# A change to a kernel

A Trainium2 kernel in raw Bass. Each change is traced through the code before it is run; then its result is given, and at the end why.

## The inputs

From the reference program:

~~~python
D_MODEL = 1024
BATCH = 1
SEQ = 512
DEPTH = 1
GRID_W = 64
CTX_LEN = 256
N_MIXERS = 4
N_MOD = 6
EPS = 1e-6
FFN_HIDDEN = -(-8 * D_MODEL // (3 * 256)) * 256
GLA_HEADS = 4
GLA_QK = D_MODEL // 2
GLA_VD = D_MODEL
GLA_DK = GLA_QK // GLA_HEADS
GLA_DV = GLA_VD // GLA_HEADS
GLA_RANK = 16
GLA_GATE_NORM = 16.0
GLA_CHUNK = 64
GLA_IN = 2 * GLA_QK + GLA_VD + D_MODEL + 2 * GLA_RANK
HY_SHORT = 3
HY_BANDS = 16
HY_EMB = 1 + 2 * HY_BANDS
HY_FILTER_DIM = 64
HY_DECAY_TARGET = 1e-2
HY_FAST_DECAY = 0.3
HY_SLOW_DECAY = 1.5
ML_HEADS = 4
ML_INNER = 2 * D_MODEL
ML_DH = ML_INNER // ML_HEADS
ML_BLOCK = 4
ML_NBLOCKS = ML_INNER // ML_BLOCK
ML_CONV = 3
ML_CHUNK = 64
S5_GROUP = 16
S5_GROUPS = D_MODEL // S5_GROUP
S5_STATE = 64
S5_DT_MIN = 1e-3
S5_DT_MAX = 1e-1
N_GLA = (DEPTH + 3) // N_MIXERS
N_HY = (DEPTH + 2) // N_MIXERS
N_ML = (DEPTH + 1) // N_MIXERS
N_S5 = DEPTH // N_MIXERS
MIX_WIDTH = D_MODEL
POOL_WIDTH = MIX_WIDTH // 2
POOL_WINDOWS = (2, 4, 8, 16)
RET_HEADS = 4
def setup_inputs(seed=0):
    out = dict(first_inputs(seed))
    for name, value in second_inputs(seed + 1).items():
        if name != "x":
            out[name + "_2"] = value
    return out
def setup_inputs(seed=0):
    import zlib
    import numpy as np
    out = dict(_drawn_inputs(seed))
    spreads = {}
    factors = {'gla_norm_g': 5.065,
     'ffn1_norm_2': 3.046,
     'pool_scale_2': 2.761,
     'ret_norm_2': 4.333,
     'ffn2_norm_2': 3.824}
    for name, (base, spread) in spreads.items():
        noise = np.random.default_rng([zlib.crc32(name.encode()), seed]).standard_normal(out[name].shape)
        drawn = base * np.exp(spread * noise) if base else spread * noise
        out[name] = jnp.asarray(drawn.astype(out[name].dtype))
    for name, factor in factors.items():
        out[name] = (out[name] * factor).astype(out[name].dtype)
    return out
~~~

## The kernel

This version passes the check below. Parts that the changes do not touch are left out, as marked.

~~~python
from contextlib import ExitStack, contextmanager
import numpy as np
import concourse.bass as bass
from concourse import mybir
ALU = mybir.AluOpType
ACT = mybir.ActivationFunctionType
F32 = mybir.dt.float32
F32R = mybir.dt.float32r
U32 = mybir.dt.uint32
P = 128
D = 1024
T = 512
TC = 256
KD = D // P
F = 2816
KF = F // P
UC = 256
CPU = UC // P
UNIT = KD * UC
EPS = 1e-6
# ... lines 21 to 28 left out
PAIRS = T // P
# ... lines 30 to 35 left out
for _name, _w in (("c", 2 * KD), ("mod_b", 6 * KD), ("norm_g", 4 * KD), ("b_gate", 2 * HG), ("gla_g", 2),
                  ("ffn1_g", KD), ("mix_g", KD), ("pool_scale", 4), ("ret_g", 4), ("ffn2_g", KD),
                  ("final_g", KD)):
    COLS[_name] = _n
# ... lines 40 to 46 stand in the diff
class Counts:
    def __init__(self, eng):
        self.eng, self.n, self.i, self.per = eng, {}, None, {}
    def expect(self, sem, more=1):
        self.n[sem] = self.n.get(sem, 0) + more
    def has(self, sem):
        return self.n.get(sem, 0) > 0
    def now(self, sem, back=0):
        value = self.n.get(sem, 0) - back
        assert value > 0, str(sem)
        if self.i is not None and self.per.get(sem, 0):
            value = self.i * self.per[sem] + value
        return value
    def next(self, sem, more=1):
        self.expect(sem, more)
        return self.now(sem)
    def upto(self, sem, value):
        self.n[sem] = max(value, self.n.get(sem, 0))
        return self.now(sem)
# ... lines 66 to 72 left out
        for sem, n in self.n.items():
# ... lines 74 to 77 left out
def build(nc, a):
    with ExitStack() as ctx:
        sems = {}
        def sem(name):
            if name not in sems:
                sems[name] = ctx.enter_context(nc.semaphore(name))
            return sems[name]
        top = [256]
        def place(name, shape, dtype=F32, at=None):
            size = int(np.prod(shape[1:])) * 4
            if at is None:
                at = top[0]
                top[0] += (size + 31) // 32 * 32
            assert at + size <= nc.sbuf_usable_end, (name, at, size)
            return nc.alloc_sbuf_tensor_at(name, shape, dtype, offset=at)
# ... lines 93 to 96 left out
        KB = 1024
        base = nc.sbuf_base
        top[0] = (base + 31) // 32 * 32
        w_raw = [place(f"w_raw{s}", [P, KD, UC]) for s in range(2)]
        w_hi = [place(f"w_hi{s}", [P, KD, UC], F32R) for s in range(2)]
        w_lo = [place(f"w_lo{s}", [P, KD, UC], F32R) for s in range(2)]
# ... lines 103 to 105 left out
        xT = place("xT", [P, KD, T])
        mod_raw = [place(f"mod_raw{s}", [P, 4, KD // 2, P], F32, x_at + 8 * KB * s) for s in range(2)]
        act_at = here(32 * KB)
        a_hi = place("a_hi", [P, KD, T], F32R, act_at)
        a_lo = place("a_lo", [P, KD, T], F32R, act_at + 16 * KB)
        y_ffn = place("y_ffn", [P, KD, T], F32, act_at)
        big = here(88 * KB)
# ... lines 113 to 120 stand in the diff
        vc = [place(f"vc{s}", [P, 2, DV], F32, big + (12 + 2 * s) * KB) for s in range(2)]
        qT = place("qT", [P, HG, T], F32, big + 16 * KB)
        v = place("v", [P, PAIRS, D], F32, big + 24 * KB)
# ... lines 124 to 126 left out
        wg_hi = place("wg_hi", [P, D], F32R, big + 32 * KB)
        small_raw = place("small_raw", [P, 2, D], F32, big + 48 * KB)
        wg = place("wg", [P, D], F32R, big + 36 * KB)
        G = place("G", [P, 2 * HG, T], F32, big + 40 * KB)
        Gc = place("Gc", [P, 2 * HG, TC], F32, big + 56 * KB)
        key_tok = [place(f"key_tok{d}", [P, PAIRS, DK], F32, big + (60 + 2 * d) * KB) for d in range(2)]
        s_in = place("s_in", [P, 2, PAIRS, DV], F32, big + 8 * KB)
        hc_hi = place("hc_hi", [P, KD, TC], F32R, big + 64 * KB)
        hc_lo = place("hc_lo", [P, KD, TC], F32R, big + 72 * KB)
# ... lines 136 to 155 left out
        tmp = [place(f"tmp{s}", [P, T]) for s in range(4)]
        col4 = place("col4", [P, 16])
        root4 = place("root4", [P, 16])
        power = place("power", [P, 16])
        dec_k = [place(x, [P, T], F32, top[0] + 2 * j * KB) for j, x in enumerate(("qd0", "kd0", "ke0"))]
        u_state = place("u_state", [P, 2, 3, DV], F32, top[0])
        here(6 * KB)
        sq_sum, sq_pool = dec_k[0], dec_k[2]
        e_mid = [[tmp[d], place(f"e_mid{d}", [P, T], F32, big + (56 + 2 * d) * KB)] for d in range(2)]
        st = tmp[2]
        ret_q, ret_k, ret_p = ([tmp[j], dec_k[i]] for i, j in enumerate((0, 1, 3)))
# ... lines 167 to 172 stand in the diff
        end16 = place("end16", [P, HG])
        sc = place("sc", [P, KD, 2])
        ident = place("ident", [P, P])
# ... lines 176 to 181 left out
        bank = [ctx.enter_context(nc.psum_tensor(f"bank{b}", [P, T], F32)) for b in range(8)]
        ready = [sem(f"bank_ready{b}") for b in range(8)]
        free = [sem(f"bank_free{b}") for b in range(8)]
        raw_loaded = [sem(f"raw_loaded{s}") for s in range(2)]
        hi_done = [sem(f"weight_hi_done{s}") for s in range(2)]
        lo_done = [sem(f"weight_lo_done{s}") for s in range(2)]
        unit_used = [sem(f"unit_used{s}") for s in range(2)]
# ... lines 189 to 199 stand in the diff
        sq_streamed, sq_stream_used = sem("square_streamed"), sem("square_stream_used")
        y_gained, y_terms, y_mixed = sem("y_gained"), sem("y_terms_summed"), sem("y_times_x_done")
        streamed_sum = sem("streamed_square_summed")
        var_done, root_done, diag_done = sem("mean_square_done"), sem("inverse_root_done"), sem("diagonal_done")
        y_squared, sum_step = sem("y_squared"), sem("square_sum_step")
        y_scaled, x_added = sem("y_scaled"), sem("x_added")
        scaled, norm_hi, norm_lo = sem("norm_scaled"), sem("norm_hi_done"), sem("norm_lo_done")
# ... lines 207 to 214 left out
        act_step, dve_step = sem("act_step"), sem("dve_step")
# ... lines 216 to 229 left out
        sums_ready, roots_ready = sem("square_sums_ready"), sem("roots_spread")
# ... lines 231 to 240 left out
        def col(name, j=0, n=1):
            return cols[:, COLS[name] + j:COLS[name] + j + n]
        def flat(t):
            return t[:].rearrange("p a b -> p (a b)")
        def spread(ap, axis, shape):
            return ap.unsqueeze(axis).to_broadcast(shape)
        block = ctx.enter_context(nc.Block())
        @block.sync
        def _(sp):
            cnt = Counts(sp)
            sp.dma_start(cols[:], a["cols"]).then_inc(cols_loaded, 16)
            sp.dma_start(ident[:], a["ident"]).then_inc(consts_loaded, 16)
            def load(s, src, width=UNIT):
                sp.wait_ge(hi_done[s], cnt.next(hi_done[s]))
                sp.wait_ge(lo_done[s], cnt.next(lo_done[s]))
                sp.dma_start(flat(w_raw[s])[:, 0:width], src).then_inc(raw_loaded[s], 16)
            def load_parts(q0, q1):
                for q in range(q0, min(q1, MOD_PARTS)):
                    g, half = q // 2, q % 2
                    if q >= 2:
                        sp.wait_ge(mod_used, q - 1)
# ... lines 262 to 283 stand in the diff
            sp.dma_start(xT[:], a["x_fm"]).then_inc(x_again, 16)
            for m in range(4):
                load(m % 2, a["gla_out"][m])
            def ffn(w_in, w_out):
                both = {x[s]: 1 for x in (hi_done, lo_done) for s in range(2)}
                for n in range(3):
                    load(n % 2, w_in[n])
                with cnt.loop(F // UC - 2, both) as i:
                    for n in (3, 4):
                        load(n % 2, w_in[bass.ds(i * 2 + n, 1)].rearrange("u p w -> p (u w)"))
                load(1, w_in[2 * F // UC - 1])
                with cnt.loop(D // UC, {x: 2 for x in both}) as i:
                    for j, (k0, k1) in enumerate(OUT_PARTS):
                        src = w_out[bass.ds(i, 1), :, k0 * UC:k1 * UC].rearrange("u p w -> p (u w)")
                        load(j % 2, src, (k1 - k0) * UC)
            ffn(a["ffn0_in"], a["ffn0_out"])
            ffn(a["ffn1_in"], a["ffn1_out"])
            for n in range(10):
                load(n % 2, a["mix_in"][n])
                if n == 1:
                    sp.wait_ge(pair_out[1], 6)
                    for dst, name in ((trig, "trig"), (decay, "decay"), (pool_w, "pool_w"), (pool_n, "pool_n")):
                        sp.dma_start(dst[:], a[name]).then_inc(mix_loaded, 16)
# ... lines 307 to 314 left out
        def _(pool):
# ... lines 316 to 358 left out
            def pooling(g):
# ... lines 360 to 362 left out
                s, turn = 1, 0
                while s < w:
# ... lines 365 to 368 left out
                    cur, s, turn = nxt, 2 * s, 1 - turn
# ... lines 370 to 383 left out
        def _(pe):
            cnt = Counts(pe)
            filled = [False] * 8
            def take(b):
                if filled[b]:
                    pe.wait_ge(free[b], cnt.next(free[b]))
                filled[b] = True
            def mm(out, lhs, rhs, first, last):
                return pe.matmul(out, lhs, rhs, start=first, stop=last, skip_group_check=True)
            def mm3(out, lhs, rhs, first, last):
                mm(out, lhs[0], rhs[0], first, False)
                mm(out, lhs[0], rhs[1], False, False)
                return mm(out, lhs[1], rhs[0], False, last)
            def weights(s, k, c):
                return w_hi[s][:, k, c * P:(c + 1) * P], w_lo[s][:, k, c * P:(c + 1) * P]
            def mod_map(g):
                pe.wait_ge(mod_used, 2 * g + 2)
                for j in range(4):
                    m = mm(bank[7][:, 4 * g + j:4 * g + j + 1], mod_sum[g % 2][:, j * P:(j + 1) * P], ones[:, 0:1], True, True)
                m.then_inc(mod_mapped, 1)
            def unit(s, banks, acts, by_chunk=None, says=None, roots_to=None):
                pe.wait_ge(lo_done[s], cnt.next(lo_done[s]))
                for b in banks:
                    take(b)
                order = [(k, c) for k in range(KD) for c in range(CPU)] if by_chunk else \
                        [(k, c) for c in range(CPU) for k in range(KD)]
                for k, c in order:
                    if by_chunk is norm_lo and c == 0:
                        pe.wait_ge(norm_lo, cnt.next(norm_lo))
                    if by_chunk is mixed_lo and c == 0 and k == KD - HR:
                        for h in range(HR):
                            broadcast(4 + h, T, tmp[h])
                    if by_chunk is mixed_lo and c == 0 and k >= KD - HR:
                        pe.wait_ge(mixed_lo, cnt.upto(mixed_lo, k + 1))
                    m = mm3(bank[banks[c]][:], weights(s, k, c), (acts[0][:, k], acts[1][:, k]), k == 0, k == KD - 1)
                    if k == KD - 1:
                        m.then_inc(says or ready[banks[c]], 1)
                    if roots_to is not None and order.index((k, c)) == KD - 1:
                        broadcast(roots_to, T, tmp[3], roots_spread)
            def token_sums(b, col0, src, n, first, last):
                for j in range(n // P):
                    m = mm(bank[b][:, col0 + j:col0 + j + 1], src[:, j * P:(j + 1) * P], ones[:, 0:1], first and j == 0, last)
                return m
            def broadcast(b, n, diag, says=roots_ready):
                pe.wait_ge(diag_done, cnt.next(diag_done))
                mm(bank[b][:, 0:n], ones[:], diag[:, 0:n], True, True).then_inc(says, 1)
            def stats_summed(b):
                token_sums(b, 0, sq_sum, T, True, True).then_inc(sums_ready, 1)
# ... lines 432 to 490 stand in the diff
                for part, c0, n in ((0, 0, T), (1, T, TC)):
                    x = 3 + 2 * part + i % 2
                    take(x)
                    filled[x] = False
                    if i >= 2:
                        pe.wait_ge(log_gate, cnt.upto(log_gate, 2 * (i - 2) + part + 1))
                    if part and i % 2 == 0 and i >= 4:
                        pe.wait_ge(ctx_tok, cnt.upto(ctx_tok, (i - 2) // 2))
# ... lines 499 to 508 stand in the diff
                for j in range(4):
                    m = pe.transpose(bank[5][:, j * P:(j + 1) * P], dec_k[0][:, j * P:(j + 1) * P], ident[:])
                m.then_inc(ctx_keys_ready, 1)
            def v_unit(h):
# ... lines 513 to 519 left out
                pe.wait_ge(lo_done[s], cnt.next(lo_done[s]))
                for b, tiles, parts in ((0, (0, 1), (a_hi, a_lo)), (1, (2, 3), (a_hi, a_lo)), (2, (0, 1), (hc_hi, hc_lo))):
                    take(b)
# ... lines 523 to 530 left out
                    m.then_inc(ready[b], 1)
# ... lines 532 to 624 left out
            for n in range(4):
                s, banks = n % 2, ((2, 3), (0, 1))[n % 2]
# ... lines 627 to 735 left out
            for n in range(6):
                banks = ((0, 1), (2, 3))[n % 2]
# ... lines 738 to 828 left out
            ret_sums_of(3).then_inc(sums_ready, 1)
            pe.wait_ge(ret_o, cnt.upto(ret_o, HR))
            pe.wait_ge(gate_silu, cnt.next(gate_silu, CPU))
            base = [cnt.n.get(pair_out[j], 0) for j in range(2)]
            for n in range(4):
                for b in range(4):
                    filled[b] = False
                if n >= 2:
                    pe.wait_ge(pair_out[n % 2], cnt.upto(pair_out[n % 2], base[n % 2] + 1))
                unit(n % 2, ((0, 1), (2, 3))[n % 2], (m_hi, m_lo), mixed_lo if n == 0 else None, mix_out)
            for j in range(2):
                pe.wait_ge(pair_out[j], cnt.upto(pair_out[j], base[j] + 2))
            for b in range(4):
                filled[b] = False
            ffn(unroll=True)
            x_summed()
        @block.scalar
        def _(act):
            cnt = Counts(act)
# ... lines 848 to 863 stand in the diff
                    else:
                        ins = nc.scalar.activation(dst[:, m], tmp[m % 2][:, 0:n], ACT.Identity, bias=shift(m))
                    ins.then_inc(norm_hi, 1)
            def copy_out(b, dst, s=None):
                act.wait_ge(ready[b], cnt.next(ready[b]))
# ... lines 869 to 895 stand in the diff
            def gate_logs(i):
                g = GATE_ORDER[i]
                parts = [(part, tmp[2 * part + i % 2][:, 0:n]) for part, n in ((0, T), (1, TC))]
                for part, t in parts:
                    b = 3 + 2 * part + i % 2
                    act.wait_ge(gates_ready, cnt.next(gates_ready))
                    if i >= 2:
                        act.wait_ge(log_gate, cnt.upto(log_gate, 2 * (i - 2) + part + 1))
                    nc.scalar.activation(t, bank[b][:, 0:t.shape[-1]], ACT.Abs, bias=col("b_gate", g)).then_inc(abs_done, 1)
                    cnt.expect(abs_done)
                for part, t in parts:
                    act.wait_ge(abs_done, cnt.now(abs_done, 1 - part))
                    nc.scalar.activation(t, t, ACT.Exp, scale=-1.0).then_inc(act_step, 1)
                    cnt.expect(act_step)
                for part, t in parts:
                    act.wait_ge(act_step, cnt.now(act_step, 1 - part))
                    nc.scalar.activation(t, t, ACT.Ln, bias=one[:, 0:1]).then_inc(ln_done, 1)
            def context_decays(h):
                act.wait_ge(ctx_end, cnt.upto(ctx_end, h + 1))
                act.wait_ge(scanned, cnt.upto(scanned, 2 * (2 * h + 2)))
                nc.scalar.activation(dec_k[0][:, 0:TC], Gc[:, h], ACT.Exp, scale=-1.0 / GATE_NORM,
                                     bias=end16[:, h:h + 1]).then_inc(ctx_exp, 1)
                nc.scalar.activation(dec_k[0][:, TC + 1:2 * TC], Gc[:, HG + h, 0:TC - 1], ACT.Exp,
                                     scale=1.0 / GATE_NORM).then_inc(ctx_exp, 1)
            def middle_decays(h):
                for d in range(2):
                    e = e_mid[d][h % 2]
                    act.wait_ge(mid_sub, 2 * h + d + 1)
                    nc.scalar.activation(G[:, d * HG + h], e[:], ACT.Exp, scale=-1.0 / GATE_NORM).then_inc(mid_exp, 1)
# ... lines 925 to 935 stand in the diff
            copy_out(0, qT[:, 0])
            copy_out(1, qT[:, 1])
            split_hi(0)
# ... lines 939 to 943 left out
            split_hi(1)
            for h in range(HG):
                act.wait_ge(ctx_keys_ready, cnt.next(ctx_keys_ready))
                if h:
                    act.wait_ge(ctx_state_ready, cnt.upto(ctx_state_ready, h))
                nc.scalar.activation(dec_k[1][:], bank[5][:], ACT.Copy).then_inc(ctx_tok, 1)
# ... lines 950 to 1166 left out
        def _(dve):
            cnt = Counts(dve)
            V = nc.vector
            def split_lo(s):
                dve.wait_ge(hi_done[s], cnt.next(hi_done[s]))
                V.tensor_tensor(flat(w_lo[s]), flat(w_raw[s]), flat(w_hi[s]).bitcast(F32), ALU.subtract).then_inc(lo_done[s], 1)
            def mod_parts(q0, q1):
                for q in range(q0, q1):
                    g, half = q // 2, q % 2
                    total = mod_sum[g % 2][:].rearrange("p (j o) -> p j o", o=P)
                    if g >= 2 and half == 0:
                        dve.wait_ge(mod_mapped, g - 1)
                    dve.wait_ge(mod_loaded[half], cnt.next(mod_loaded[half], 16))
                    for k in range(KD // 2):
                        w, x = mod_raw[half][:, :, k], sc[:, half * (KD // 2) + k, 0:1]
                        done = mod_step if k < KD // 2 - 1 else mod_used
                        if half == 0 and k == 0:
                            V.tensor_scalar(total, w, x, None, ALU.mult).then_inc(done, 1)
                        else:
                            if k:
                                dve.wait_ge(mod_step, cnt.now(mod_step))
                            else:
                                dve.wait_ge(mod_used, cnt.now(mod_used))
                            V.scalar_tensor_tensor(total, w, x, total, ALU.mult, ALU.add).then_inc(done, 1)
                        cnt.expect(done)
# ... lines 1192 to 1194 left out
            def diagonal(dst, n, c0=0):
                V.tensor_tensor(dst[:, 0:n * P].rearrange("p (t q) -> p t q", q=P), spread(ident[:], 1, [P, n, P]),
                                spread(root4[:, c0:c0 + n], 2, [P, n, P]), ALU.mult).then_inc(diag_done, 1)
            def stats(b, diag, n=PAIRS):
                mean_square(b, n, D)
                dve.wait_ge(root_done, cnt.next(root_done))
                diagonal(diag, n)
                dve.wait_ge(roots_ready, cnt.next(roots_ready))
            def norm_parts(src, b, gains, n, hi, lo, shift=None):
                def lower(m):
                    dve.wait_ge(norm_hi, cnt.next(norm_hi))
                    t = tmp[m % 2][:, 0:n]
                    up = hi[:, m].bitcast(F32)
                    if shift is None:
                        V.tensor_tensor(lo[:, m], t, up, ALU.subtract).then_inc(norm_lo, 1)
                        cnt.expect(norm_lo)
                    else:
                        V.scalar_tensor_tensor(lo[:, m], t, shift(m), up, ALU.add, ALU.subtract).then_inc(norm_lo, 1)
                        cnt.expect(norm_lo)
                for m in range(KD):
                    if m >= 2:
                        dve.wait_ge(norm_lo, cnt.now(norm_lo))
                    V.scalar_tensor_tensor(tmp[m % 2][:, 0:n], src[:, m], gains(m), bank[b][:, 0:n], ALU.mult, ALU.mult).then_inc(scaled, 1)
                    cnt.expect(scaled)
                    if m:
                        lower(m - 1)
                lower(KD - 1)
# ... lines 1222 to 1228 stand in the diff
                    dve.wait_ge(sq_streamed, cnt.next(sq_streamed))
                    if m:
# ... lines 1231 to 1277 stand in the diff
            dve.wait_ge(masks_set, 1)
            V.tensor_tensor(masks[:, 0], masks[:, 0], ident[:], ALU.subtract).then_inc(masks_set, 1)
            V.memset(reset[:], 1.0).then_inc(reset_set, 1)
# ... lines 1281 to 1283 left out
            def log_gates(i):
                g = GATE_ORDER[i]
                parts = ((G, 0, T), (Gc, 1, TC))
                for dst, part, n in parts:
                    dve.wait_ge(abs_done, cnt.next(abs_done))
                    V.tensor_scalar(dst[:, g], bank[3 + 2 * part + i % 2][:, 0:n], col("b_gate", g), 0.0, ALU.add, ALU.min).then_inc(log_min, 1)
                    cnt.expect(log_min)
                for dst, part, n in parts:
                    dve.wait_ge(ln_done, cnt.next(ln_done))
                    dve.wait_ge(log_min, cnt.now(log_min, 1 - part))
                    V.tensor_tensor(dst[:, g], dst[:, g], tmp[2 * part + i % 2][:, 0:n], ALU.subtract).then_inc(log_gate, 1)
                    cnt.expect(log_gate)
                for dst, part, n in parts:
                    dve.wait_ge(log_gate, cnt.now(log_gate, 1 - part))
                    x = dst[:, g, ::-1] if part == 0 and g >= HG else dst[:, g]
                    keep = reset[:] if part == 0 else one[:, 0:1].to_broadcast([P, n])
                    V.tensor_tensor_scan(x, keep, x, 0.0, ALU.mult, ALU.add).then_inc(scanned, 1)
# ... lines 1301 to 1317 left out
            def block_factors():
                mids, lasts = ([G[:, d * HG:(d + 1) * HG].rearrange("p h (t q) -> p h t q", q=BLK)[:, :, :, at[d]] for d in range(2)]
                               for at in (MID, END))
                dve.wait_ge(scanned, cnt.now(scanned))
                for d in range(2):
# ... lines 1323 to 1325 left out
                    V.tensor_tensor(x[:, :, to], lasts[d][:, :, frm], mids[d][:, :, frm], ALU.subtract).then_inc(dve_step, 1)
                    V.tensor_copy(x[:, :, first:first + 1], mids[d][:, :, first:first + 1]).then_inc(small_sum, 1)
                    dve.wait_ge(dve_step, cnt.next(dve_step))
                    V.tensor_tensor(x[:, :, to], x[:, :, to], mids[d][:, :, to], ALU.add).then_inc(small_sum, 1)
            def less_middle(h):
                for d in range(2):
                    x = G[:, d * HG + h].rearrange("p (t q) -> p t q", q=BLK)
                    V.tensor_tensor(e_mid[d][h % 2][:].rearrange("p (t q) -> p t q", q=BLK), x,
                                    x[:, :, MID[d]:MID[d] + 1].to_broadcast([P, PAIRS, BLK]), ALU.subtract).then_inc(mid_sub, 1)
            def middle_parts(h):
                for d in range(2):
                    g, e = G[:, d * HG + h], e_mid[d][h % 2]
                    dve.wait_ge(mid_exp, 4 * h + 2 * d + 1)
# ... lines 1339 to 1345 stand in the diff
                if h < 2:
                    log_gates(4 + 2 * h)
                    log_gates(5 + 2 * h)
                elif h == 2:
# ... lines 1350 to 1354 left out
                mod_parts(parts_at[h], parts_at[h + 1])
                dve.wait_ge(ready[2], cnt.next(ready[2]))
                V.tensor_copy(flat(vc[h % 2]), bank[2][:]).then_inc(free[2], 1)
                split_lo(h % 2)
# ... lines 1359 to 1397 left out
            V.tensor_tensor(mod[:, 2 * KD:, 0], bank[7][:, 0:4 * KD], col("mod_b", 2 * KD, 4 * KD), ALU.add).then_inc(free[7], 1)
            cnt.expect(free[7])
            dve.wait_ge(free[7], cnt.now(free[7]))
            V.tensor_tensor(gain[:, 2], mod[:, 2 * KD:3 * KD, 0], col("norm_g", KD, KD), ALU.mult)
            V.tensor_tensor(gain[:, 4], mod[:, 5 * KD:, 0], col("norm_g", 3 * KD, KD), ALU.mult)
            V.scalar_tensor_tensor(gain[:, 3], mod[:, 4 * KD:5 * KD, 0], 1.0, col("norm_g", 2 * KD, KD), ALU.add, ALU.mult).then_inc(dve_step, 1)
# ... lines 1404 to 1454 left out
            def residual_roots(n):
# ... lines 1456 to 1461 left out
                c0 = PAIRS * (n + 1)
# ... lines 1463 to 1516 left out
            def sum_pair(banks, chunks, half, to_x, j, squares):
                dst = xT if to_x else y_ffn
# ... lines 1519 to 1540 left out
            def ffn(to_x, scaled=True, last_ffn=False, pair=False):
# ... lines 1542 to 1587 left out
                def out_body(i, final=False):
                    for j in range(2):
# ... lines 1590 to 1602 left out
                        chunks = [bass.ds(i * 4 + (2 * j + c), 1) if not isinstance(i, int) else 4 * i + 2 * j + c for c in range(CPU)]
# ... lines 1604 to 1646 left out
            def rotate(n):
                dst = kr if n < 4 else qr
# ... lines 1649 to 1799 left out
def kernel(x, c, ctx, c_ctx, mod_w, mod_b, norm_g, ffn_w_in, ffn_w_out, gla_w_in, gla_w_gate, gla_b_gate,
# ... lines 1801 to 1812 left out
    mod = np.asarray(mod_w)[0]
# ... lines 1814 to 1827 left out
        "mod01": _units(mod[:, :2 * D]), "mod25": _tiles(mod[:, 2 * D:]),
# ... lines 1829 to 1851 left out
~~~

## The check

Each version is built for the chip and then run in the instruction-level simulator with its race detector on. The run must end, and the outputs must be finite and agree with the reference within bounds. A version can fail by a data race, a semaphore race, a deadlock, NaN or inf, wrong values, a read of memory that it has not written, or a refusal by the build. The simulator fills memory that was never written with NaN and refuses most reads of bytes that still belong to an earlier tile.

## Change 1, to the kernel above

~~~diff
--- before.py
+++ after.py
@@ -40,7 +40,6 @@
     _n += _w
 NCOLS = _n
 GATE_ORDER = [d * HG + h for h in range(HG) for d in range(2)]
-FIRST_MODS = 4
 MOD_PARTS = 16
 PAIR_ORDER = ((0, 0), (0, 1), (1, 0), (0, 2), (1, 1), (0, 3), (0, 4), (1, 2), (0, 5), (1, 3), (0, 6), (0, 7),
               (1, 4), (1, 5), (1, 6), (1, 7))
@@ -113,8 +112,10 @@
         g_hi = place("g_hi", [P, KF, T], F32R, big)
         g_lo = place("g_lo", [P, KF, T], F32R, big + 44 * KB)
         mod_w = [place(f"mod_w{n}", [P, KD, UC], F32, at) for n, at in
-                 enumerate([act_at + 8 * KB * n for n in range(4)] + [big + n * KB for n in (8, 16, 40, 56)])]
-        mod_rows = place("mod_rows", [P, 4, T], F32, big + 80 * KB)
+                 enumerate((act_at, act_at + 8 * KB, big + 8 * KB, big + 40 * KB,
+                            act_at + 16 * KB, act_at + 24 * KB, big + 16 * KB, big + 56 * KB))]
+        mod_rows = [place(f"mod_rows{s}", [P, T], F32, big + (80 + 2 * s) * KB) for s in range(2)]
+        sc_wide = place("sc_wide", [P, KD, 32], F32, big + 84 * KB)
         kT = place("kT", [P, HG, T], F32, big)
         cT = place("cT", [P, KD, TC], F32, big)
         kcT = place("kcT", [P, HG, TC], F32, big + 8 * KB)
@@ -167,6 +168,7 @@
         small = place("small", [P, 2, HG, PAIRS])
         ssq = place("ssq", [P, 16])
         x_var = place("x_var", [P, PAIRS])
+        turn = place("turn", [P, 2])
         cols = place("cols", [P, NCOLS])
         mod = place("mod", [P, 6 * KD, 2])
         gain = place("gain", [P, 5, KD])
@@ -189,11 +191,13 @@
         mod_w_loaded = [sem(f"mod_weights_loaded{n}") for n in range(8)]
         masks_set, reset_set = sem("masks_set"), sem("reset_set")
         rows_ready, rows_copied = sem("modulation_rows_ready"), sem("modulation_rows_copied")
-        cols_ready = sem("modulation_columns_ready")
+        cols_ready, cols_added = sem("modulation_columns_ready"), sem("modulation_columns_added")
+        wide_set, turn_set = sem("wide_condition_set"), sem("turning_columns_set")
         mod_loaded, mod_used = [sem(f"mod_part_loaded{s}") for s in range(2)], sem("mod_part_summed")
         mod_step, mod_mapped = sem("mod_sum_step"), sem("mod_columns_summed")
         x_again = sem("x_loaded_again")
-        cols_loaded, x_loaded, c_loaded = sem("cols_loaded"), sem("x_loaded"), sem("context_loaded")
+        cols_loaded, c_loaded = sem("cols_loaded"), sem("context_loaded")
+        x_loaded = [sem(f"x_loaded{i}") for i in range(4)]
         rank_loaded, consts_loaded = sem("rank_weights_loaded"), sem("constants_loaded")
         mix_loaded, stored = sem("mix_constants_loaded"), sem("out_stored")
         const_set, silu_c_done, mods_done = sem("constants_set"), sem("silu_c_done"), sem("modulation_done")
@@ -262,22 +266,26 @@
                     w = KD // 2 * P
                     sp.dma_start(mod_raw[half][:].rearrange("p j k o -> p j (k o)"),
                                  a["mod25"][4 * g:4 * g + 4, :, half * w:(half + 1) * w].rearrange("j p w -> p j w")).then_inc(mod_loaded[half], 16)
-            for n in range(8):
-                sp.dma_start(flat(mod_w[n]), a["mod01"][n]).then_inc(mod_w_loaded[n], 16)
-                if n == FIRST_MODS - 1:
-                    sp.dma_start(xT[:], a["x_fm"]).then_inc(x_loaded, 16)
-                    sp.dma_start(cT[:], a["ctx_fm"]).then_inc(c_loaded, 16)
+            def load_mods(p):
+                for n in (p, 4 + p):
+                    sp.dma_start(flat(mod_w[n]), a["mod01"][n]).then_inc(mod_w_loaded[n], 16)
+            load_mods(0)
+            for i in range(4):
+                sp.dma_start(xT[:, 2 * i:2 * i + 2], a["x_fm"][:, 2 * i:2 * i + 2]).then_inc(x_loaded[i], 16)
             sp.dma_start(flat(w_raw[0]), a["gla_in"][0]).then_inc(raw_loaded[0], 16)
+            for p in range(1, 4):
+                load_mods(p)
+            sp.dma_start(flat(w_raw[1]), a["gla_in"][1]).then_inc(raw_loaded[1], 16)
+            sp.dma_start(cT[:], a["ctx_fm"]).then_inc(c_loaded, 16)
             sp.dma_start(small_raw[:], a["rank_w"]).then_inc(rank_loaded, 16)
-            sp.dma_start(flat(w_raw[1]), a["gla_in"][1]).then_inc(raw_loaded[1], 16)
             load(0, a["gla_in"][2])
             sp.wait_ge(norm_lo, KD)
             load_parts(0, 2)
             load(1, a["gla_in"][3])
-            load_parts(2, 7)
+            load_parts(2, 6)
             for m in range(4, 8):
                 load(m % 2, a["gla_in"][m])
-            for m, q0, q1 in ((8, 7, 9), (9, 9, 11), (10, 11, 13), (11, 13, 16)):
+            for m, q0, q1 in ((8, 6, 9), (9, 9, 11), (10, 11, 13), (11, 13, 16)):
                 load_parts(q0, q1)
                 load(m % 2, a["gla_in"][m])
             sp.wait_ge(mod_used, MOD_PARTS)
@@ -432,59 +440,82 @@
                 broadcast(b, T, tmp[3])
             pe.wait_ge(const_set, 3)
             pe.wait_ge(consts_loaded, 16)
-            pe.wait_ge(silu_c_done, 1)
-            def mod_columns(b):
-                pe.wait_ge(rows_copied, b + 1)
-                for j in range(4 * b, 4 * b + 4):
-                    m = mm(bank[7][:, 2 * j:2 * j + 2], mod_rows[0:2, b, (j % 4) * P:(j % 4 + 1) * P], ident[0:2, 0:2],
-                           True, True)
-                if b == 3:
-                    m.then_inc(cols_ready, 1)
-            for n in range(8):
-                pe.wait_ge(mod_w_loaded[n], 16)
-                for k in range(KD):
-                    m = mm(bank[n // 2][0:2, (n % 2) * UC:(n % 2 + 1) * UC], sc[:, k], mod_w[n][:, k], k == 0, k == KD - 1)
-                if n % 2:
-                    m.then_inc(rows_ready, 1)
-                elif n:
-                    mod_columns(n // 2 - 1)
-                if n == 5:
-                    pe.wait_ge(streamed_sum, KD)
-                    token_sums(6, 0, sq_sum, T, True, True).then_inc(sums_ready, 1)
-                if n == 6:
-                    pe.wait_ge(streamed_sum, 2 * KD)
-                    token_sums(5, 0, dec_k[1], TC, True, True).then_inc(sums_ready, 1)
-            broadcast(6, T, tmp[3])
-            broadcast(5, TC, dec_k[2])
-            mod_columns(3)
+            pe.wait_ge(wide_set, 2)
+            def mod_lines(p):
+                b = (2, 4)[p % 2]
+                if p >= 2:
+                    pe.wait_ge(rows_copied, p - 1)
+                for w, n in enumerate((p, 4 + p)):
+                    pe.wait_ge(mod_w_loaded[n], 16)
+                    for k in range(KD):
+                        m = mm(bank[b][0:32, w * UC:(w + 1) * UC], sc_wide[:, k], mod_w[n][:, k], k == 0, k == KD - 1)
+                m.then_inc(rows_ready, 1)
+            def mod_columns(p):
+                pe.wait_ge(rows_copied, p + 1)
+                if p:
+                    pe.wait_ge(cols_added, p)
+                for w in range(2):
+                    for c in range(CPU):
+                        j = w * KD + CPU * p + c
+                        m = mm(bank[7][:, 2 * j:2 * j + 2], mod_rows[p % 2][0:32, w * UC + c * P:w * UC + (c + 1) * P], turn[0:32],
+                               True, True)
+                m.then_inc(cols_ready, 1)
+            def first_roots(b, n, count):
+                pe.wait_ge(root_done, count)
+                for t in range(n):
+                    m = mm(bank[b][:, t * P:(t + 1) * P], root4[:, t:t + 1].to_broadcast([P, P]), ident[:], True, True)
+                m.then_inc(roots_ready, 1)
+            def k_part(u, ks):
+                for k in ks:
+                    pe.wait_ge(norm_lo, cnt.upto(norm_lo, k + 1))
+                    for c in range(CPU):
+                        b = 3 * u + c
+                        m = mm3(bank[b][:], weights(u, k, c), (a_hi[:, k], a_lo[:, k]), k == 0, k == KD - 1)
+                        if k == KD - 1:
+                            m.then_inc(ready[b], 1)
+                            filled[b] = True
+            mod_lines(0)
+            pe.wait_ge(streamed_sum, KD)
+            token_sums(6, 0, sq_sum, T, True, True).then_inc(sums_ready, 1)
+            first_roots(6, PAIRS, 1)
+            pe.wait_ge(turn_set, 3)
+            mod_columns(0)
+            mod_lines(1)
+            pe.wait_ge(lo_done[0], cnt.next(lo_done[0]))
+            for p in range(1, 4):
+                k_part(0, (2 * p - 2, 2 * p - 1))
+                mod_columns(p)
+                if p < 3:
+                    mod_lines(p + 1)
+            pe.wait_ge(lo_done[1], cnt.next(lo_done[1]))
+            k_part(1, range(4))
+            k_part(0, (6, 7))
+            pe.wait_ge(streamed_sum, 2 * KD)
+            token_sums(5, 0, dec_k[1], TC, True, True).then_inc(sums_ready, 1)
+            k_part(1, (4, 5))
+            first_roots(5, TC // P, 2)
+            k_part(1, (6, 7))
             def low_rank():
                 pe.wait_ge(rank_lo, 1)
-                for b, n, parts in ((3, T, (a_hi, a_lo)), (4, TC, (hc_hi, hc_lo))):
+                for b, n, parts in ((6, T, (a_hi, a_lo)), (2, TC, (hc_hi, hc_lo))):
                     for k in range(KD):
-                        if b == 4:
+                        if b == 2:
                             pe.wait_ge(norm_lo, cnt.next(norm_lo))
                         m = mm3(bank[b][:, 0:n], (wr_hi[:, k], wr_lo[:, k]), (parts[0][:, k], parts[1][:, k]), k == 0, k == KD - 1)
                     m.then_inc(glr_ready, 1)
-                filled[3] = filled[4] = True
-            def gla_unit(n, banks, cx):
-                s = n % 2
-                unit(s, banks, (a_hi, a_lo), norm_lo if n == 0 else None)
-                if n == 0:
-                    low_rank()
-                if cx is not None:
-                    take(cx)
-                    for c in range(CPU):
-                        for k in range(KD):
-                            m = mm3(bank[cx][:, c * TC:(c + 1) * TC], weights(s, k, c), (hc_hi[:, k], hc_lo[:, k]),
-                                    k == 0, k == KD - 1)
-                    m.then_inc(ready[cx], 1)
-            gla_unit(0, (0, 1), 2)
-            pe.wait_ge(free[3], cnt.next(free[3]))
-            pe.wait_ge(free[4], cnt.next(free[4]))
-            filled[3] = filled[4] = False
+                filled[6] = filled[2] = True
+            def context_keys_of(s, b):
+                take(b)
+                for c in range(CPU):
+                    for k in range(KD):
+                        m = mm3(bank[b][:, c * TC:(c + 1) * TC], weights(s, k, c), (hc_hi[:, k], hc_lo[:, k]),
+                                k == 0, k == KD - 1)
+                m.then_inc(ready[b], 1)
+            low_rank()
+            context_keys_of(0, 5)
+            filled[5] = True
+            context_keys_of(1, 2)
             mod_map(0)
-            gla_unit(1, (3, 4), 5)
-            mod_map(1)
             pe.wait_ge(rank_lo, 3)
             def gates(i):
                 g = GATE_ORDER[i]
@@ -499,10 +530,11 @@
                     mm(bank[x][:, 0:n], wg[:, g * P:(g + 1) * P], glr[:, c0:c0 + n], True, True).then_inc(gates_ready, 1)
             gates(0)
             gates(1)
-            gla_unit(2, (0, 1), None)
+            unit(0, (0, 1), (a_hi, a_lo))
+            mod_map(1)
             gates(2)
             gates(3)
-            gla_unit(3, (0, 1), None)
+            unit(1, (0, 1), (a_hi, a_lo))
             def context_keys(h):
                 pe.wait_ge(ctx_key, cnt.next(ctx_key))
                 pe.wait_ge(log_gate, cnt.upto(log_gate, 2 * (2 * h + 3) if h < 2 else 16))
@@ -848,16 +880,17 @@
             def split_hi(s):
                 act.wait_ge(raw_loaded[s], cnt.next(raw_loaded[s], 16))
                 nc.scalar.activation(flat(w_hi[s]), flat(w_raw[s]), ACT.Copy).then_inc(hi_done[s], 1)
-            def stream_squares(src, n, summed=False):
-                for m in range(KD):
-                    if summed:
-                        act.wait_ge(x_added, cnt.next(x_added))
+            def stream_squares(src, n, chunks):
+                for m in chunks:
+                    if n == T and m % 2 == 0:
+                        act.wait_ge(x_loaded[m // 2], 16)
                     if m >= 2:
                         act.wait_ge(streamed_sum, cnt.next(streamed_sum))
                     nc.scalar.activation(tmp[m % 2][:, 0:n], src[:, m], ACT.Square).then_inc(sq_streamed, 1)
-                cnt.expect(streamed_sum, 2)
-            def norm_his(dst, n, shift=None):
-                for m in range(KD):
+                if KD - 1 in chunks:
+                    cnt.expect(streamed_sum, 2)
+            def norm_his(dst, n, shift=None, chunks=range(KD)):
+                for m in chunks:
                     act.wait_ge(scaled, cnt.next(scaled))
                     if shift is None:
                         ins = nc.scalar.activation(dst[:, m], tmp[m % 2][:, 0:n], ACT.Copy)
@@ -869,27 +902,31 @@
                 nc.scalar.activation(dst, bank[b][:], ACT.Copy).then_inc(s or free[b], 1)
             act.wait_ge(cols_loaded, 16)
             nc.scalar.activation(flat(sc), col("c", 0, 2 * KD), ACT.Silu).then_inc(silu_c_done, 1)
-            def copy_rows(b):
-                act.wait_ge(rows_ready, b + 1)
-                nc.scalar.activation(mod_rows[0:2, b], bank[b][0:2, :], ACT.Copy).then_inc(rows_copied, 1)
+            def copy_rows(p):
+                act.wait_ge(rows_ready, p + 1)
+                nc.scalar.activation(mod_rows[p % 2][0:32], bank[(2, 4)[p % 2]][0:32], ACT.Copy).then_inc(rows_copied, 1)
+            def first_his(p):
+                norm_his(a_hi, T, lambda m: mod[:, m, 0:1], (CPU * p, CPU * p + 1))
+            stream_squares(xT, T, range(4))
             copy_rows(0)
-            act.wait_ge(x_loaded, 16)
-            stream_squares(xT, T)
+            stream_squares(xT, T, range(4, KD))
+            split_hi(0)
+            first_his(0)
             copy_rows(1)
+            first_his(1)
+            copy_rows(2)
+            first_his(2)
+            split_hi(1)
+            copy_rows(3)
+            first_his(3)
             act.wait_ge(c_loaded, 16)
             act.wait_ge(streamed_sum, cnt.now(streamed_sum))
-            stream_squares(cT, TC)
-            copy_rows(2)
-            split_hi(0)
-            copy_rows(3)
-            act.wait_ge(mods_done, cnt.next(mods_done))
-            norm_his(a_hi, T, lambda m: mod[:, m, 0:1])
+            stream_squares(cT, TC, range(KD))
             act.wait_ge(rank_loaded, 16)
             nc.scalar.activation(flat(wr_hi), small_raw[:, 0], ACT.Copy).then_inc(rank_hi, 1)
             nc.scalar.activation(wg_hi[:], small_raw[:, 1], ACT.Copy).then_inc(rank_hi, 1)
             norm_his(hc_hi, TC, lambda m: mod[:, m, 1:2])
-            split_hi(1)
-            for b, c0, n in ((3, 0, T), (4, T, TC)):
+            for b, c0, n in ((6, 0, T), (2, T, TC)):
                 act.wait_ge(glr_ready, cnt.next(glr_ready))
                 nc.scalar.activation(glr[:, c0:c0 + n], bank[b][:, 0:n], ACT.Copy).then_inc(glr_hi, 1)
             nc.scalar.preload_act_table_set("natural_log_exp_and_others")
@@ -925,11 +962,11 @@
                     nc.scalar.activation(e[:], e[:], ACT.Exp, scale=1.0 / GATE_NORM).then_inc(mid_exp, 1)
             copy_out(0, kT[:, 0])
             copy_out(1, kT[:, 1])
-            act.wait_ge(ready[2], cnt.next(ready[2]))
-            split_hi(0)
             copy_out(3, kT[:, 2])
             copy_out(4, kT[:, 3])
             act.wait_ge(ready[5], cnt.next(ready[5]))
+            split_hi(0)
+            act.wait_ge(ready[2], cnt.next(ready[2]))
             split_hi(1)
             gate_logs(0)
             gate_logs(1)
@@ -1222,7 +1259,18 @@
             V.memset(power[:], -0.5).then_inc(const_set, 1)
             V.memset(one[:], 1.0).then_inc(const_set, 1)
             V.memset(ones[:], 1.0).then_inc(const_set, 1)
-            for dst, n in ((sq_sum, T), (dec_k[1], TC)):
+            V.memset(flat(sc_wide), 0.0).then_inc(wide_set, 1)
+            dve.wait_ge(wide_set, 1)
+            dve.wait_ge(silu_c_done, 1)
+            V.tensor_copy(sc_wide[:, :, 0:2], sc[:]).then_inc(wide_set, 1)
+            dve.wait_ge(consts_loaded, 16)
+            i4 = ident[:].rearrange("p (g r) -> p g r", r=32)
+            V.tensor_tensor(turn[:], i4[:, 0, 0:2], i4[:, 1, 0:2], ALU.add).then_inc(turn_set, 1)
+            dve.wait_ge(turn_set, 1)
+            V.tensor_tensor(turn[:], turn[:], i4[:, 2, 0:2], ALU.add).then_inc(turn_set, 1)
+            dve.wait_ge(turn_set, 2)
+            V.tensor_tensor(turn[:], turn[:], i4[:, 3, 0:2], ALU.add).then_inc(turn_set, 1)
+            def stream_sums(dst, n):
                 V.memset(dst[:, 0:n], 0.0).then_inc(dve_step, 1)
                 dve.wait_ge(dve_step, cnt.next(dve_step))
                 for m in range(KD):
@@ -1231,47 +1279,66 @@
                         dve.wait_ge(streamed_sum, cnt.now(streamed_sum))
                     V.tensor_tensor(dst[:, 0:n], dst[:, 0:n], tmp[m % 2][:, 0:n], ALU.add).then_inc(streamed_sum, 1)
                     cnt.expect(streamed_sum)
-            dve.wait_ge(consts_loaded, 16)
+            stream_sums(sq_sum, T)
             mean_square(6, PAIRS, D)
             V.tensor_scalar(x_var[:], bank[6][:, 0:PAIRS], 1.0 / D, EPS, ALU.mult, ALU.add)
+            split_lo(0)
             dve.wait_ge(root_done, cnt.next(root_done))
-            diagonal(tmp[3], PAIRS)
-            split_lo(0)
+            dve.wait_ge(roots_ready, cnt.next(roots_ready))
+            dve.wait_ge(cols_loaded, 16)
+            def pair_mods(p):
+                j = slice(CPU * p, CPU * (p + 1))
+                dve.wait_ge(cols_ready, p + 1)
+                V.tensor_tensor(mod[:, 0:2 * KD].rearrange("p (w j) v -> p w j v", w=2)[:, :, j],
+                                bank[7][:, 0:4 * KD].rearrange("p (w j v) -> p w j v", w=2, v=2)[:, :, j],
+                                spread(col("mod_b", 0, 2 * KD).rearrange("p (w j) -> p w j", w=2)[:, :, j], 3, [P, 2, CPU, 2]),
+                                ALU.add).then_inc(cols_added, 1)
+                dve.wait_ge(cols_added, p + 1)
+                for u in range(2):
+                    V.scalar_tensor_tensor(gain[:, u, j], mod[:, KD + CPU * p:KD + CPU * (p + 1), u], 1.0,
+                                           col("norm_g", CPU * p, CPU), ALU.add, ALU.mult).then_inc(mods_done, 1)
+                    cnt.expect(mods_done)
+                dve.wait_ge(mods_done, cnt.now(mods_done))
+            def first_norm(p):
+                for m in (CPU * p, CPU * p + 1):
+                    if m >= 2:
+                        dve.wait_ge(norm_lo, cnt.now(norm_lo, 1 - m % 2))
+                    V.scalar_tensor_tensor(tmp[m % 2][:], xT[:, m], gain[:, 0, m:m + 1], bank[6][:], ALU.mult, ALU.mult).then_inc(scaled, 1)
+                    cnt.expect(scaled)
+                for m in (CPU * p, CPU * p + 1):
+                    dve.wait_ge(norm_hi, cnt.next(norm_hi))
+                    V.scalar_tensor_tensor(a_lo[:, m], tmp[m % 2][:], mod[:, m, 0:1], a_hi[:, m].bitcast(F32),
+                                           ALU.add, ALU.subtract).then_inc(norm_lo, 1)
+                    cnt.expect(norm_lo)
+            for p in range(4):
+                if p == 3:
+                    split_lo(1)
+                pair_mods(p)
+                first_norm(p)
+            dve.wait_ge(norm_lo, cnt.now(norm_lo))
+            stream_sums(dec_k[1], TC)
             mean_square(5, 2, D)
-            dve.wait_ge(root_done, cnt.next(root_done))
-            diagonal(dec_k[2], 2)
-            dve.wait_ge(roots_ready, cnt.next(roots_ready, 2))
-            dve.wait_ge(cols_loaded, 16)
-            dve.wait_ge(cols_ready, 1)
-            V.tensor_tensor(mod[:, 0:2 * KD], bank[7][:, 0:4 * KD].rearrange("p (j v) -> p j v", v=2),
-                            spread(col("mod_b", 0, 2 * KD), 2, [P, 2 * KD, 2]), ALU.add).then_inc(dve_step, 1)
-            dve.wait_ge(dve_step, cnt.next(dve_step))
-            for u in range(2):
-                V.scalar_tensor_tensor(gain[:, u], mod[:, KD:2 * KD, u], 1.0, col("norm_g", 0, KD), ALU.add, ALU.mult).then_inc(mods_done, 1)
-                cnt.expect(mods_done)
-            dve.wait_ge(mods_done, cnt.now(mods_done))
-            norm_parts(xT, 6, lambda m: gain[:, 0, m:m + 1], T, a_hi, a_lo, lambda m: mod[:, m, 0:1])
-            dve.wait_ge(norm_lo, cnt.now(norm_lo))
             dve.wait_ge(rank_hi, cnt.next(rank_hi))
             V.tensor_tensor(flat(wr_lo), small_raw[:, 0], flat(wr_hi).bitcast(F32), ALU.subtract).then_inc(rank_lo, 1)
             dve.wait_ge(rank_hi, cnt.next(rank_hi))
             V.tensor_copy(wg[0:64, :], wg_hi[0:64, :].bitcast(F32)).then_inc(rank_lo, 1)
             V.tensor_tensor(wg[64:128, :], small_raw[64:128, 1], wg_hi[64:128, :].bitcast(F32), ALU.subtract).then_inc(rank_lo, 1)
+            dve.wait_ge(root_done, cnt.next(root_done))
+            dve.wait_ge(roots_ready, cnt.next(roots_ready))
             norm_parts(cT, 5, lambda m: gain[:, 1, m:m + 1], TC, hc_hi, hc_lo, lambda m: mod[:, m, 1:2])
-            split_lo(1)
             mod_parts(0, 2)
-            for b, c0, n in ((3, 0, T), (4, T, TC)):
+            for b, c0, n in ((6, 0, T), (2, T, TC)):
                 dve.wait_ge(glr_hi, cnt.next(glr_hi))
                 for r in (32, 96):
                     g = glr[r:r + 32, c0:c0 + n]
                     ins = V.tensor_tensor(g, bank[b][r:r + 32, 0:n], g.bitcast(F32), ALU.subtract)
                 ins.then_inc(free[b], 1)
-            mod_parts(2, 5)
+            dve.wait_ge(ready[5], cnt.next(ready[5]))
+            V.tensor_copy(kcT[:, 0:2].rearrange("p a b -> p (a b)"), bank[5][:]).then_inc(free[5], 1)
+            split_lo(0)
+            mod_parts(2, 4)
             dve.wait_ge(ready[2], cnt.next(ready[2]))
-            V.tensor_copy(kcT[:, 0:2].rearrange("p a b -> p (a b)"), bank[2][:]).then_inc(free[2], 1)
-            split_lo(0)
-            dve.wait_ge(ready[5], cnt.next(ready[5]))
-            V.tensor_copy(kcT[:, 2:4].rearrange("p a b -> p (a b)"), bank[5][:]).then_inc(free[5], 1)
+            V.tensor_copy(kcT[:, 2:4].rearrange("p a b -> p (a b)"), bank[2][:]).then_inc(free[2], 1)
             split_lo(1)
             V.tensor_tensor_scan(masks[:, 0], one[:, 0:1].to_broadcast([P, P]), ident[:], 0.0, ALU.mult, ALU.add).then_inc(masks_set, 1)
             V.tensor_tensor(masks[:, 1], ones[:], ident[:], ALU.add).then_inc(masks_set, 1)
@@ -1339,7 +1406,7 @@
                     V.tensor_tensor(g, g, kT[:, h], ALU.mult).then_inc(km_done, 1)
                     dve.wait_ge(mid_exp, 4 * h + 2 * d + 2)
                     V.scalar_tensor_tensor(e[:], e[:], DK ** -0.5, qT[:, h], ALU.mult, ALU.mult).then_inc(qm_done, 1)
-            parts_at = (5, 7, 10, 13, 16)
+            parts_at = (4, 7, 10, 13, 16)
             for h in range(HG):
                 if h + 1 < HG:
                     context_key(h + 1)
~~~

### Trace

1. The diff, in order.
 - `FIRST_MODS` goes. `mod_w[2..6]` are re-placed, `mod_rows` becomes two [P,T] tiles at big+80K and big+82K, `sc_wide` takes big+84K, and `turn` [P,2] is new.
 - Semaphores: `cols_added`, `wide_set`, `turn_set` are new, and `x_loaded` becomes four.
 - SP: weights load in pairs (p, 4+p), xT in four pieces, cT later; the `load_parts` splits move.
 - PE: `mod_lines` (banks 2, 4), `mod_columns` (bank 7), `first_roots` (banks 6, 5) in place of `broadcast`, `k_part` (banks 0, 1, 3, 4), `low_rank` on banks 6 and 2, context keys on 5 and 2.
 - ACT: squares, row copies, a_hi and splits are interleaved per pair; the cT squares move after all of a_hi.
 - DVE: `sc_wide` and `turn` are built; `stream_sums`, `pair_mods`, `first_norm` replace the whole-width passes; the `diagonal` calls before the roots go.

2. Placement. `UNIT` is 8*256*4 = 8 KiB. `mod_w[0]`,`[1]` cover a_hi chunks 0-3 and 4-7; `mod_w[4]`,`[5]` cover a_lo the same way. Is a_hi[0] written while `mod_w[0]` is still read? `first_his(0)` waits `scaled`, behind `pair_mods(0)`'s `cols_ready >= 1`, which PE posts after `mod_lines(0)`. a_hi[4], a_lo[4] come after `cols_ready >= 3`, past `mod_lines(1)`. cT is big+0..8K, `mod_w[2]` is 8..16K, `mod_w[6]` 16..24K, `mod_w[3]` 40..48K, `small_raw` 48..56K, `mod_w[7]` 56..64K, hc 64..80K, the rows 80..84K, `sc_wide` 84..85K: none of these overlaps another.

3. Operands of the new matmuls. `turn[p,v]` sums ident columns 0, 32, 64, 96 plus v, so it is 1 where p%32 = v; rows 0..31 pick rows 0 and 1. `sc_wide` is zeroed, then columns 0:2 are filled; PE waits `wide_set` 2 and `turn_set` 3. Both are written before being read. `first_roots` gives out[m,n] = sum_k root4[k,t]*ident[k,n] = root4[n,t], the intended spread.

4. PSUM accumulation. `mod_lines` starts a second group (w=1) in a bank after w=0 has ended. The Trainium skill's page on PSUM says a starting matmul clears the bits of the whole bank, not the data; the w=0 group adds nothing more, so it is intact. Banks 0 and 1 in `k_part` hold one group each.

5. Row and column turns. p=0 uses bank 2 and `mod_rows[0]`; p=1 bank 4 and `[1]`; p=2 bank 2 again after `rows_copied >= 1`; p=3 bank 4 after `>= 2`. `copy_rows(2)` overwrites `mod_rows[0]` after `rows_ready` 3, posted after `mod_columns(0)` on PE, whose matmuls complete in program order. Bank 7 is rewritten only after `cols_added >= p`. Bank 4 goes to `k_part(1)` after `mod_columns(3)` waited `rows_copied >= 4`. These close.

6. Progress. PE `k_part(0,(0,1))` needs `norm_lo` 2, hence `pair_mods(0)` (`cols_ready` 1, already posted) and `first_his(0)`. ACT then runs `copy_rows(1)`, whose `rows_ready` 2 was posted before `k_part`. The middle trip p=2 and the last p=3 repeat this; `split_lo(1)` on DVE needs `split_hi(1)`, which ACT runs after `first_his(2)`. No cycle shows in the printed lines.

7. Bank 6 and the removed `diagonal`. The old PE line `broadcast(6, T, tmp[3])` waited `diag_done`. DVE posted that after
 `V.tensor_scalar(x_var[:], bank[6][:, 0:PAIRS], ...)`.
 The new PE line is `pe.wait_ge(root_done, count)`, with count 1. Does `root_done` imply that the `x_var` read has ended? `root_done` is waited on by DVE after `x_var` and likely stems from another engine, fed by `mean_square`, whose body is left out; `x_var` is issued after `mean_square` and increments nothing. PE's last waits before the matmuls of `first_roots(6, ...)` are `streamed_sum` 8 and `root_done` 1. No printed line orders the `x_var` read of bank 6 columns 0..3 before the matmuls that write bank 6 columns 0..511. DVE's later `split_lo(0)` increments only `lo_done[0]`, which PE waits on after `first_roots`. The read and write are unordered in one bank, which the PSUM page counts as a collision if they meet.

8. `tmp` between `first_norm` and the cT squares. ACT's counts: chunks 2..7 give `streamed_sum` 1..6, and the extra 2 make 8. After `first_his(3)` ACT runs
 `act.wait_ge(c_loaded, 16)`, `act.wait_ge(streamed_sum, cnt.now(streamed_sum))` (8), then `activation(tmp[m % 2][:, 0:n], src[:, m], ACT.Square)` for m=0 and 1, with n=256 and no further wait.
 Who still reads `tmp[0]` and `tmp[1]`? `first_norm(3)` on DVE waits `norm_hi` 7, then reads `tmp[0]` for a_lo[:,6]; waits `norm_hi` 8, then reads `tmp[1]` for a_lo[:,7].
 `norm_hi` 8 is posted by ACT's instruction immediately before the squares. `streamed_sum` 8 was reached before any scaling, so it holds nothing back. Nothing on ACT waits for `norm_lo` 7 or 8.

9. Does anything else hold ACT there? cT is requested by SP without a wait after the weight loads, so `c_loaded` depends only on DMA and says nothing of DVE. The old order closed this by squaring cT before any `first_norm`-like write, with `mods_done` waited ahead of `norm_his`; that wait is gone. DVE does wait `norm_lo` 8 before `stream_sums(dec_k[1], TC)`, which guards DVE's own pass and not ACT's writes. So ACT's writes of `tmp[0][:,0:256]` and `tmp[1][:,0:256]` are unordered against DVE's reads.

10. Remaining places. `root4` is rewritten for the context after DVE waited `roots_ready` 1, so `first_roots(6)` has read it. The second `split_hi(0)` waits `ready[5]` and the second `split_hi(1)` waits `ready[2]`, both after PE's last use of those weights. `mod_raw` over xT is loaded after `norm_lo >= 8`, when every scaling of xT has finished.

11. Forecast. At least two orderings are missing: bank 6 (`x_var` against `first_roots`) and `tmp[0..1]` (the cT squares against the last two a_lo reads). Neither depends on values, and a detector that works from ordering should report the earlier one, or at latest the second. Nothing in the printed lines deadlocks or is refused before them. A data race is expected.

Verdict before the run: it fails with a data race (chance of passing: 4 in 100).

### Result

The version failed with a data race.

~~~text
PsumBankConflict: PSUM bank conflict (core 0): PE WRITE(bank6) and the earlier DVE READ(bank6) both use PSUM bank 6, partitions 0-31, and nothing orders them: the earlier instruction is DVE instruction #19 and engine PE is only synchronized with DVE instructions through #18.
Prior Instruction I-6994 : DVE TensorScalarPtr out=[dt.float32@x_var_151_set:[[4, 128], [1, 4]]] in=[dt.float32@bank6_set:[[512, 128], [1, 4]], 0.0009765625, 0.000001] op0=AluOpType.mult reverse0=False op1=AluOpType.add reverse1=False apply_transpose=False is_tensor_scalar_addr=False is_scalar_tensor_tensor=False is_tensor_tensor_scan=False negate_second_output=False 
Current Instruction I-840 :  PE Matmult wait:S[inverse_root_done]>=1 out=[dt.float32@bank6_set:[[512, 128], [1, 128]]] in=[dt.float32@ident_158_set:[[128, 128], [1, 128]], dt.float32@root4_141_set:[[16, 128], [0, 128]]] start_tensor_calc=True stop_tensor_calc=True tile_size=(128, 128) tile_position=(0, 0) 
~~~

## Trying a fix

Step 7: DVE #19 is the `x_var` read of bank 6; PE's `inverse_root_done` wait reaches only #18. A repair must give that read its own increment, awaited before `first_roots(6, PAIRS, 1)`. Steps 8 and 9 name the `tmp` gap; ACT needs `norm_lo` 8.

~~~diff
--- before.py
+++ after.py
@@ -194,4 +194,5 @@
         cols_ready, cols_added = sem("modulation_columns_ready"), sem("modulation_columns_added")
         wide_set, turn_set = sem("wide_condition_set"), sem("turning_columns_set")
+        x_var_read = sem("x_variance_read")
         mod_loaded, mod_used = [sem(f"mod_part_loaded{s}") for s in range(2)], sem("mod_part_summed")
         mod_step, mod_mapped = sem("mod_sum_step"), sem("mod_columns_summed")
@@ -478,4 +479,5 @@
             pe.wait_ge(streamed_sum, KD)
             token_sums(6, 0, sq_sum, T, True, True).then_inc(sums_ready, 1)
+            pe.wait_ge(x_var_read, 1)
             first_roots(6, PAIRS, 1)
             pe.wait_ge(turn_set, 3)
@@ -920,4 +922,5 @@
             copy_rows(3)
             first_his(3)
+            act.wait_ge(norm_lo, KD)
             act.wait_ge(c_loaded, 16)
             act.wait_ge(streamed_sum, cnt.now(streamed_sum))
@@ -1282,5 +1285,5 @@
             stream_sums(sq_sum, T)
             mean_square(6, PAIRS, D)
-            V.tensor_scalar(x_var[:], bank[6][:, 0:PAIRS], 1.0 / D, EPS, ALU.mult, ALU.add)
+            V.tensor_scalar(x_var[:], bank[6][:, 0:PAIRS], 1.0 / D, EPS, ALU.mult, ALU.add).then_inc(x_var_read, 1)
             split_lo(0)
             dve.wait_ge(root_done, cnt.next(root_done))
~~~

PE now writes bank 6 only after the `x_var` read. ACT squares cT only after DVE has read `tmp[0]` and `tmp[1]` for `a_lo[:, 6]` and `a_lo[:, 7]`. Neither wait closes a cycle: `x_var` follows `mean_square`, and `first_norm(3)` needs nothing ACT does later. The new semaphore is raised once. The remaining risk is a fault in left-out lines, such as the Pool root code, hidden so far by the early stop. Chance of passing: 77 in 100.

The patched version passed the check.

The run confirms that nothing else fails once both waits are in; the patched version was not run on a chip. Both are cures by order. The `norm_lo` wait was not tested alone, so no run proves its need. It is a little stricter than needed: the m=0 square of cT needs only `norm_lo` 7, for `tmp[0]`. The try's sentence that a repair must give the `x_var` read its own increment is also too strict: a wait by PE on a later DVE increment, such as the first of `lo_done[0]`, would order the read as `diag_done` did before. The forecast's "Pool root code" is a guess at left-out lines.

## Why change 1 failed

A semaphore covers only work that its increment follows; an increment fed by an earlier instruction says nothing of a later read. This follows from DVE's printed order, with `x_var` after `mean_square`. Before the change, PE's `broadcast(6, T, tmp[3])` waited `diag_done`, which DVE's `diagonal(tmp[3], PAIRS)` posted after the read.

For `tmp`, a count reached before a buffer's later readers start cannot guard its next write; `streamed_sum` 8 was such a count.

The Trainium skill's page on PSUM says hardware neither arbitrates nor stalls when TensorE writes and VectorE reads one bank and quadrant: it raises an error, and colliding reads mostly return wrong data. A chip would be harmed if the two overlap; if PE wrote first, `x_var` would be computed from the spread roots instead of the sums. Neither case was run on a chip.

The trace in hindsight. The forecast was right, and step 7 decided it: the removed `diag_done` wait was the only printed order between the `x_var` read and PE's write. The message confirms that pair.

Steps 8 and 9 named a second fault, and recounting the waits bears them out. No run shows it: the failing run stopped earlier, and the patched version carried both waits from its only run.

Step 7 left the body of `mean_square` open, since it is not printed; the message settled that point by counting DVE's instructions. Steps 7, 8 and 9 hold.

To carry over. When a wait is replaced by an earlier semaphore, list every read and write that the old increment followed and that the new semaphore does not cover; here a bank read without an increment lost its only order against the next write of that bank.
